# A change to a kernel

A Trainium2 kernel in raw Bass. Each change is traced through the code before it is run; then its result is given, and at the end why.

## The inputs

From the reference program:

~~~python
D_MODEL = 1024
BATCH = 1
SEQ = 2048
DEPTH = 1
DEC_BATCH = 8
DEC_SEQ = 4
PAST_LEN = 2048
PAGE_SIZE = 128
D_MIX = 1024
N_HEADS = 8
NOPE_DIM = 64
ROPE_DIM = 32
V_DIM = 64
Q_RANK = 256
KV_RANK = 128
ATT_W = N_HEADS * V_DIM
POOL_WINDOWS = (2, 4, 8, 16)
POOL_GROUPS = len(POOL_WINDOWS)
POOL_W = 256
POOL_GW = POOL_W // POOL_GROUPS
POOL_HIST = max(POOL_WINDOWS) - 1
CONV_W = D_MIX - ATT_W - POOL_W
CONV_K = 31
CONV_HIST = CONV_K - 1
IN_COLS = Q_RANK + KV_RANK + ROPE_DIM + POOL_W + 2 * CONV_W + D_MIX
SPLIT_AT = (Q_RANK,
            Q_RANK + KV_RANK,
            Q_RANK + KV_RANK + ROPE_DIM,
            Q_RANK + KV_RANK + ROPE_DIM + POOL_W,
            Q_RANK + KV_RANK + ROPE_DIM + POOL_W + 2 * CONV_W)
ATT_SCALE = (NOPE_DIM + ROPE_DIM) ** -0.5
ROPE_THETA = 10000.0
Q_BLOCK = 128
EPS = 1e-6
kernel_name = 'hymba_mla_pool_conformer_decode_step'
_drawn_inputs = setup_inputs
def setup_inputs(seed: int = 0) -> dict:
    key = jax.random.key(seed)
    ks = jax.random.split(key, 32)
    f32 = jnp.float32
    n_pages = PAST_LEN // PAGE_SIZE
    n_used = DEC_BATCH * n_pages
    n_phys = n_used + max(1, n_used // 4)
    def nrm(k, shape, scale=1.0):
        return scale * jax.random.normal(k, shape, f32)
    def gain(k, shape):
        return 1.0 + 0.1 * jax.random.normal(k, shape, f32)
    page_table = jax.random.permutation(ks[4], n_phys)[:n_used].reshape(DEC_BATCH, n_pages).astype(jnp.int32)
    return {
        'x_prompt': nrm(ks[0], (BATCH, SEQ, D_MODEL)),
        'x_sample': nrm(ks[1], (DEC_BATCH, DEC_SEQ, D_MODEL)),
        'cache_ckv': nrm(ks[2], (DEPTH, n_phys, PAGE_SIZE, KV_RANK)),
        'cache_krope': nrm(ks[3], (DEPTH, n_phys, PAGE_SIZE, ROPE_DIM)),
        'page_table': page_table,
        'state_pool': nrm(ks[5], (DEPTH, DEC_BATCH, POOL_HIST, POOL_W)),
        'state_conv': nrm(ks[6], (DEPTH, DEC_BATCH, CONV_HIST, CONV_W), 0.5),
        'norm_pre': gain(ks[7], (DEPTH, D_MODEL)),
        'w_in': nrm(ks[8], (DEPTH, D_MODEL, IN_COLS), D_MODEL ** -0.5),
        'q_norm': gain(ks[9], (DEPTH, Q_RANK)),
        'w_uq': nrm(ks[10], (DEPTH, Q_RANK, N_HEADS * (NOPE_DIM + ROPE_DIM)), Q_RANK ** -0.5),
        'kv_norm': gain(ks[11], (DEPTH, KV_RANK)),
        'w_uk': nrm(ks[12], (DEPTH, KV_RANK, N_HEADS, NOPE_DIM), KV_RANK ** -0.5),
        'w_uv': nrm(ks[13], (DEPTH, KV_RANK, N_HEADS, V_DIM), KV_RANK ** -0.5),
        'pool_w': nrm(ks[14], (DEPTH, POOL_GROUPS, POOL_GW, POOL_GW), POOL_GW ** -0.5),
        'pool_scale': gain(ks[15], (DEPTH, POOL_W)),
        'conv_dw': nrm(ks[16], (DEPTH, CONV_K, CONV_W), CONV_K ** -0.5),
        'conv_b': nrm(ks[17], (DEPTH, CONV_W), 0.02),
        'conv_ln_g': gain(ks[18], (DEPTH, CONV_W)),
        'conv_ln_b': nrm(ks[19], (DEPTH, CONV_W), 0.02),
        'conv_pw': nrm(ks[20], (DEPTH, CONV_W, CONV_W), CONV_W ** -0.5),
        'w_out': nrm(ks[21], (DEPTH, D_MIX, D_MODEL), D_MIX ** -0.5),
        'norm_post': gain(ks[22], (DEPTH, D_MODEL)),
    }
def setup_inputs(seed=0):
    import zlib
    import numpy as np
    out = dict(_drawn_inputs(seed))
    spreads = {}
    factors = {'cache_krope': 3.063, 'q_norm': 5.24, 'conv_b': 3.694, 'conv_ln_b': 6.494}
    for name, (base, spread) in spreads.items():
        noise = np.random.default_rng([zlib.crc32(name.encode()), seed]).standard_normal(out[name].shape)
        drawn = base * np.exp(spread * noise) if base else spread * noise
        out[name] = __import__('jax').numpy.asarray(drawn.astype(out[name].dtype))
    for name, factor in factors.items():
        out[name] = (out[name] * factor).astype(out[name].dtype)
    return out
~~~

## The kernel

This version passes the check below. Parts that the changes do not touch are left out, as marked.

~~~python
from contextlib import ExitStack
import concourse.bass as bass
from concourse import mybir
from concourse.alu_op_type import AluOpType as ALU
F32 = mybir.dt.float32
F32R = mybir.dt.float32r
BF16 = mybir.dt.bfloat16
I32 = mybir.dt.int32
ACT = mybir.ActivationFunctionType
AXX = mybir.AxisListType.X
P = 128
D_MODEL, D_MIX = 1024, 1024
SEQ, DEC_BATCH, DEC_SEQ = 2048, 8, 4
SAMPLES = DEC_BATCH * DEC_SEQ
HEADS, NOPE, ROPE, VDIM = 8, 64, 32, 64
HALF = ROPE // 2
Q_RANK, KV_RANK = 256, 128
POOL_W, CONV_W = 256, 256
POOL_HIST, CONV_K = 15, 31
CONV_HIST = CONV_K - 1
ATT_W = HEADS * VDIM
PAGE, N_PAGES = 128, 16
EPS = 1e-6
GROUP = 512
TILES = GROUP // P
GROUPS = SEQ // GROUP
KC = D_MODEL // P
TOK_COLS = Q_RANK + KV_RANK + ROPE
IN1 = TOK_COLS + 2 * CONV_W + POOL_W
QC, CC = Q_RANK // P, CONV_W // P
UH = POOL_HIST + 1
PASSES = ((0, 0), (1, 0), (0, 1))
# ... lines 33 to 41 left out
class Banks:
# ... lines 43 to 45 left out
        self.done = [sem(f"{name}_done{b}") for b in range(self.n)]
        self.free = [sem(f"{name}_free{b}") for b in range(self.n)]
    def count(self, it, job):
        return it * self.per + job // self.n + 1
    def wait_free(self, eng, it, job):
        eng.wait_ge(self.free[job % self.n], self.count(it, job))
        return self.t[job % self.n]
    def wait_done(self, eng, it, job):
        eng.wait_ge(self.done[job % self.n], self.count(it, job))
        return self.t[job % self.n]
def stage1(nc, a, keep):
    ctx = ExitStack()
    with ctx:
        def sb(name, shape, dt=F32):
            return ctx.enter_context(nc.sbuf_tensor(name, shape, dt))
# ... lines 61 to 64 left out
        ident, rstd_all = keep["ident"], keep["rstd_all"]
        w_in = sb("w_in", [P, 2, KC, IN1], F32R)
# ... lines 67 to 72 left out
        conv_b, inv_w = cols[:, 16:18], cols[:, 18:20]
        dw = cols[:, 20:].rearrange("p (c k) -> p c k", c=CC)
        g_kv = sb("g_kv", [P, KV_RANK])
        half, eps = sb("half", [P, 2 * TILES]), sb("eps", [P, 2 * TILES])
        zero, inv_rank = sb("zero", [P, 1]), sb("inv_rank", [P, 2 * TILES])
# ... lines 78 to 84 left out
        with nc.sbuf_tensor("stage", [P, 2, IN1], F32) as stage, nc.Block() as block:
            @block.sync
            def _(sp):
# ... lines 88 to 95 left out
            def _(act):
# ... lines 97 to 101 left out
            def _(dve):
# ... lines 103 to 114 left out
        hT = sb("hT", [P, 2, KC, GROUP], F32R)
        xtok = sb("xtok", [P, D_MODEL])
        junk = sb("junk", [P, Q_RANK], BF16)
        ssx, rx = sb("ssx", [P, TILES]), sb("rx", [P, TILES])
        ssq, rq = sb("ssq", [P, 2 * TILES]), sb("rq", [P, 2 * TILES])
        rb = sb("rb", [P, GROUP])
        zt = sb("zt", [P, TILES, TOK_COLS])
        krd = sb("krd", [P, TILES, P])
        rope4 = sb("rope4", [P, 4, TILES, HALF])
# ... lines 124 to 126 left out
        cst = sb("cst", [P, TILES, ROPE])
        sg = sb("sg", [P, GROUP])
        krt = sg
        aT = sb("aT", [P, CC, CONV_HIST + GROUP])
# ... lines 131 to 136 left out
        st6, mv, ry = sb("st6", [P, TILES, 6]), sb("mv", [P, TILES, 2]), sb("ry", [P, TILES])
        qst, kst = sb("qst", [P, 2, GROUP]), sb("kst", [P, 2, GROUP])
        aS = sb("aS", [P, CC, DEC_BATCH, CONV_HIST + DEC_SEQ])
        uS = sb("uS", [P, CC, DEC_BATCH, UH + DEC_SEQ])
        pw, plw = sb("pw", [P, CC, CONV_W]), sb("plw", [P, CC, P])
        mm = Banks(sem, "mm", [ctx.enter_context(nc.psum_tensor(f"mm{i}", [P, GROUP], F32)) for i in range(4)], 28)
        tr = Banks(sem, "tr", [ctx.enter_context(nc.psum_tensor(f"tr{i}", [P, GROUP], F32)) for i in range(2)], 6)
        cv = Banks(sem, "cv", [ctx.enter_context(nc.psum_tensor(f"cv{i}", [P, GROUP], F32)) for i in range(2)], 6)
        s = {n: sem(n) for n in (
            "const", "split", "hT_free", "xtok_ld", "xtok_free", "rx", "rx_free", "rb", "u_ld",
            "sgate", "sig", "aval", "glu", "a_free", "upool", "u_free", "conv", "z", "zt_free", "ckv_out",
            "ssq", "rq", "nrm", "kr", "krd_free", "kr_out", "hi", "pair", "krt", "krt_out", "cs_ld", "cst_ld", "cs_free",
            "qst", "kst", "d", "pool", "mv", "ry", "yn", "act", "prep", "tail_out", "rmid", "stats", "x_hi", "rstd", "vmid")}
        xt_ld = [sem(f"xt_ld{i}") for i in range(4)]
# ... lines 151 to 161 stand in the diff
                self.n, self.tiles, self.rows = (SAMPLES, 1, SAMPLES) if smp else (GROUP, TILES, P)
            def wait(self, eng, name, per, n):
                eng.wait_ge(s[name] if isinstance(name, str) else name, self.it * per + n)
            def bl(self, ap):
                return ap.rearrange("p (b l) -> p b l", l=DEC_SEQ) if self.smp else ap
        def over_groups(eng, group, tail, between=None):
            group(Group(0, False), None)
            with eng.Fori(1, GROUPS) as it:
# ... lines 170 to 172 left out
            group(Group(GROUPS, True), Group(GROUPS - 1, False))
            tail(Group(GROUPS, True))
        with nc.Block() as block:
            @block.sync
            def _(sp):
# ... lines 178 to 180 left out
                sp.dma_start(aS[:, :, :, 0:CONV_HIST], a["state_conv"]).then_inc(s["const"], 16)
                sp.dma_start(uS[:, :, :, 1:UH], a["state_pool"]).then_inc(s["const"], 16)
                def store_rest(G, uses):
                    rows = bass.ds(SEQ if G.smp else G.it * GROUP, G.n)
                    for n in uses:
                        G.wait(sp, "kst", KST, n + 1)
                        src = kst[:, n % 2, 0:G.n]
                        if n < 4:
                            dst = a["KT"][n * P:(n + 1) * P, rows]
                        elif n < 8:
                            if G.smp:
                                src = kst[0:SAMPLES, n % 2, :]
                                dst = a["V"][SEQ + (n - 4) * SAMPLES:SEQ + (n - 3) * SAMPLES, :]
                            else:
                                src = kst[:, n % 2, :]
                                dst = a["V"][bass.ds(G.it * GROUP + (n - 4) * P, P), :]
                        else:
                            dst = a["Y"][ATT_W + (n - 8) * P:ATT_W + (n - 7) * P, rows]
                        sp.dma_start(dst, src).then_inc(k_out[n % 2], 16)
                def tail(G):
                    store_rest(G, range(10, KST))
                def group(G, before):
                    it = G.it
                    first = SEQ if G.smp else it * GROUP
                    rows = bass.ds(first, G.n)
                    G.wait(sp, "cs_free", 1, 1)
# ... lines 207 to 214 stand in the diff
                    if G.smp:
                        sp.dma_start(a["ckv_s"], lat[:, 0, :]).then_inc(s["ckv_out"], 16)
                        G.wait(sp, "kr", 1, 2)
                        sp.dma_start(a["krope_s"], rot[:, 0, :]).then_inc(s["kr_out"], 16)
                    else:
# ... lines 220 to 225 stand in the diff
                        G.wait(sp, "qst", HEADS, h + 1)
                        sp.dma_start(a["QT"][h * P:(h + 1) * P, rows], qst[:, h % 2, 0:G.n]).then_inc(q_out[h % 2], 16)
                    store_rest(G, range(10))
                def histories():
                    sp.wait_ge(s["u_free"], GROUPS + 1)
                    sp.dma_start(a["pool_p"].rearrange("(c p) n -> p c n", p=P), uT[:, :, 1:UH]).then_inc(s["tail_out"], 16)
                    sp.wait_ge(s["a_free"], GROUPS + 1)
                    sp.dma_start(a["conv_p"].rearrange("(c p) n -> p c n", p=P), aT[:, :, 0:CONV_HIST]).then_inc(s["tail_out"], 16)
                over_groups(sp, group, tail, histories)
                sp.dma_start(a["pool_s"], uS[:, :, :, DEC_SEQ + 1:]).then_inc(s["tail_out"], 16)
                sp.dma_start(a["conv_s"], aS[:, :, :, DEC_SEQ:]).then_inc(s["tail_out"], 16)
                sp.wait_ge(s["tail_out"], 64)
                for name in ("ckv_out", "kr_out", "krt_out"):
                    sp.wait_ge(s[name], 16 * (GROUPS + 2))
                for i in range(2):
                    sp.wait_ge(q_out[i], 16 * (HEADS // 2 * (GROUPS + 1) + 1))
                    sp.wait_ge(k_out[i], 16 * (KST // 2 * (GROUPS + 1) + 1))
            @block.gpsimd
            def _(pool):
# ... lines 245 to 250 left out
                def load_chunk(first, k):
                    pool.dma_start(xbuf(k), a["xT"][k * P:(k + 1) * P, bass.ds(first, GROUP)]).then_inc(xt_ld[k % 4], 16)
                for k in range(4):
                    load_chunk(0, k)
                pool.memset(krd[:, :, :], 0.0).then_inc(s["prep"], 1)
                pool.memset(aT[:, :, 0:CONV_HIST], 0.0).then_inc(s["prep"], 1)
                pool.memset(uT[:, :, 0:UH], 0.0).then_inc(s["prep"], 1)
                pool.memset(uS[:, :, :, 0:1], 0.0).then_inc(s["prep"], 1)
                pool.memset(rstd_all[:, :], 0.0).then_inc(s["prep"], 1)
                pool.wait_ge(s["prep"], 5)
                pool.wait_ge(s["const"], 80)
                def rms_x(value):
                    pool.tensor_tensor(ssx[:, :], ssx[:, :], eps[:, 0:TILES], ALU.add).then_inc(s["rmid"], 1)
                    pool.wait_ge(s["rmid"], value)
                    pool.tensor_tensor(rx[:, :], ssx[:, :], half[:, 0:TILES], ALU.pow).then_inc(s["rx"], 1)
# ... lines 266 to 268 left out
                def second_parts(g):
                    for k in range(KC):
                        pool.wait_ge(s["x_hi"], g * KC + k + 1)
                        pool.tensor_tensor(hT[:, 1, k, :], xbuf(k), f32(hT[:, 0, k, :]), ALU.subtract).then_inc(s["split"], 1)
                        if k + 4 < KC:
                            pool.wait_ge(s["split"], g * KC + k + 1)
                            load_chunk(g * GROUP, k + 4)
                def inv_std(G):
                    nt, rows = G.tiles, G.rows
                    G.wait(pool, "mv", TILES, nt)
                    pool.tensor_tensor(mv[0:rows, 0:nt, 1], mv[0:rows, 0:nt, 1], eps[0:rows, 0:nt], ALU.add).then_inc(s["vmid"], 1)
                    G.wait(pool, "vmid", 1, 1)
                    pool.tensor_tensor(ry[0:rows, 0:nt], mv[0:rows, 0:nt, 1], half[0:rows, 0:nt], ALU.pow).then_inc(s["ry"], 1)
                second_parts(0)
                pool.wait_ge(s["xtok_free"], TILES)
                rms_x(1)
                def group(G, before):
                    it, n, nt, rows = G.it, G.n, G.tiles, G.rows
                    done = [0]
                    def step(ins):
                        ins.then_inc(s["pool"], 1)
                        done[0] += 1
                        G.wait(pool, "pool", POOL_OPS, done[0])
                    if not G.smp:
# ... lines 293 to 298 stand in the diff
                        v = aS[:, c, :, CONV_HIST:] if G.smp else aT[:, c, CONV_HIST:]
                        pool.tensor_tensor(v, v, G.bl(sg[:, 0:n]), ALU.mult).then_inc(s["glu"], 1)
                        if before and c == 0:
                            inv_std(before)
                    G.wait(pool, "upool", CC, CC)
                    L = UH + (DEC_SEQ if G.smp else GROUP)
                    def cut(t, c0, c1, p0, lo, hi):
                        if not G.smp:
# ... lines 307 to 311 left out
                    def both(c0, c1, f):
                        if not G.smp:
                            return [f(c0, c1)]
                        return [f(c, c + 1) for c in range(c0, c1)]
                    def add(dst, src, c0, c1, p0, lo, w):
# ... lines 317 to 331 left out
                    if not G.smp:
                        for k in (2, 3):
                            load_chunk(it * GROUP + GROUP, k)
                    for c in range(CC):
                        if G.smp:
                            part = sA[:, :, :].rearrange("p c n -> p (c n)")[:, c * DEC_BATCH * L:(c + 1) * DEC_BATCH * L].rearrange("p (b n) -> p b n", b=DEC_BATCH)[:, :, UH:]
                            last = pool.tensor_tensor(part, part, spread(inv_w[:, c:c + 1], part), ALU.mult)
                        else:
                            step(pool.tensor_tensor(sA[:, c, UH:2 * UH], sA[:, c, UH:2 * UH],
                                                    icnt[:, bass.ds(it, 1), c, :].rearrange("p o n -> p (o n)"), ALU.mult))
                            last = pool.tensor_tensor(sA[:, c, 2 * UH:L], sA[:, c, 2 * UH:L], spread(inv_w[:, c:c + 1], sA[:, c, 2 * UH:L]), ALU.mult)
                        step(last)
                    for c in range(CC):
                        pool.tensor_tensor(cut(sA, c, c + 1, 0, UH, L), cut(sA, c, c + 1, 0, UH, L), cut(u, c, c + 1, 0, UH, L),
                                           ALU.subtract).then_inc(s["d"], 1)
# ... lines 347 to 368 stand in the diff
                        G.wait(pool, "rx_free", 1, 1)
                        rms_x(it + 2)
                    assert G.smp or done[0] == POOL_OPS, done
                over_groups(pool, group, inv_std)
            @block.scalar
            def _(act):
                def load_xtok(row):
                    act.dma_start(xtok[:, :], a["x"][bass.ds(row, P), :]).then_inc(s["xtok_ld"], 16)
                def square_x(g, j):
                    act.wait_ge(s["xtok_ld"], g * (16 * TILES) + 16 * (j + 1))
                    act.activation(xtok[:, :], xtok[:, :], ACT.Square, scale=D_MODEL ** -0.5, accum_out=ssx[:, j:j + 1]).then_inc(s["xtok_free"], 1)
                    act.wait_ge(s["xtok_free"], g * TILES + j + 1)
                    if j + 1 < TILES:
                        load_xtok(g * GROUP + (j + 1) * P)
                def first_part(g, k):
                    act.wait_ge(xt_ld[k % 4], g * (4 * KC) + 16 * (k // 4 + 1))
                    act.activation(hT[:, 0, k, :], xbuf(k), ACT.Copy).then_inc(s["x_hi"], 1)
# ... lines 386 to 391 left out
                def stage_out(G, u, banks, job, rows_=P, cols_=None, **scale):
# ... lines 393 to 395 left out
                    act.activation(kst[0:rows_, u % 2, 0:w], bank[0:rows_, 0:w], ACT.Copy, **scale).then_inc(s["kst"], 1)
                    G.wait(act, "kst", KST, u + 1)
                    act.sem_inc(banks.free[job % banks.n], 1)
                def tail(G):
                    n = G.n
                    cv.wait_done(act, G.it, YB + 1)
                    for c in range(CC):
                        bank = cv.wait_done(act, G.it, YB + c)
                        act.activation(ya[:, c, 0:n], bank[:, 0:n], ACT.Silu, scale=ln_g[:, c:c + 1], bias=ln_b[:, c:c + 1]).then_inc(s["act"], 1)
                        G.wait(act, "act", CC, c + 1)
                        act.sem_inc(cv.free[(YB + c) % cv.n], 1)
                    for c in range(CC):
                        stage_out(G, 10 + c, cv, CV + c)
                def group(G, before):
# ... lines 410 to 427 stand in the diff
                        G.wait(act, "z", TILES, j + 1)
                        act.sem_inc(mm.free[(TOK0 + j) % mm.n], 1)
                        act.activation(junk[0:rows, 0:Q_RANK], zt[0:rows, j, 0:Q_RANK], ACT.Square,
                                       accum_out=ssq[0:rows, j:j + 1]).then_inc(s["ssq"], 1)
                        G.wait(act, "ssq", 2 * TILES, 2 * j + 1)
# ... lines 433 to 439 stand in the diff
                        act.activation(dst, bank[:, 0:n], ACT.Copy).then_inc(s["hi"], 1)
                    bank = tr.wait_done(act, it, T_KR)
                    G.wait(act, "krt_out", 16, 16)
                    act.activation(krt[NOPE:P, 0:n], bank[NOPE:P, 0:n], ACT.Copy).then_inc(s["krt"], 1)
                    G.wait(act, "krt", 1, 1)
                    act.sem_inc(tr.free[T_KR % tr.n], 1)
                    if not G.smp:
                        G.wait(act, "hT_free", 1, 1)
                        G.wait(act, "rx", 1, 1)
                        for k in range(6):
                            first_part(it + 1, k)
                            if k in (3, 5):
                                square_x(it + 1, k // 4)
                    for u in range(8):
                        if u < 4:
                            stage_out(G, u, mm, K0 + u)
                        else:
# ... lines 457 to 464 stand in the diff
            @block.vector
            def _(dve):
                dve.wait_ge(s["prep"], 5)
                dve.wait_ge(s["const"], 80)
                def stats(G):
                    rows = G.rows
# ... lines 471 to 475 left out
                    for j in range(G.tiles):
                        G.wait(dve, "yn", 2 * TILES, j + 1)
                        dve.sem_inc(s["stats"], 1)
                        dve.bn_aggr(mv[0:rows, j, :], st6[0:rows, j, :]).then_inc(s["mv"], 1)
                def normalise(G):
                    rows = G.rows
                    G.wait(dve, "ry", 1, 1)
                    for j in range(G.tiles):
                        v = cv.t[(YF + j // 2) % cv.n][0:rows, (j % 2) * CONV_W:(j % 2 + 1) * CONV_W]
                        dve.tensor_scalar(yn[0:rows, j, :], v, mv[0:rows, j, 0:1], ry[0:rows, j:j + 1], ALU.subtract, ALU.mult).then_inc(s["yn"], 1)
# ... lines 486 to 512 stand in the diff
                    for c in range(CC):
                        bank = mm.wait_done(dve, it, T0 + 2 * c)
                        if c:
                            G.wait(dve, "glu", CC, 1)
                        dve.tensor_tensor(sg[:, 0:n], bank[:, 0:n], rb[:, 0:n], ALU.mult).then_inc(s["sgate"], 1)
                        G.wait(dve, "sgate", CC, c + 1)
                        dve.sem_inc(mm.free[(T0 + 2 * c) % mm.n], 1)
                        if before and c:
                            normalise(before)
                        run(4 * c)
                        bank = mm.wait_done(dve, it, T0 + 2 * c + 1)
                        dst = aS[:, c, :, CONV_HIST:] if G.smp else aT[:, c, CONV_HIST:]
                        dve.tensor_tensor(dst, G.bl(bank[:, 0:n]), G.bl(rb[:, 0:n]), ALU.mult).then_inc(s["aval"], 1)
                        G.wait(dve, "aval", CC, c + 1)
                        dve.sem_inc(mm.free[(T0 + 2 * c + 1) % mm.n], 1)
                        if before and c == 0:
                            stats(before)
                        run(4)
                    G.wait(dve, "u_free", 1, 1)
                    for c in range(CC):
                        bank = mm.wait_done(dve, it, T0 + 4 + c)
                        dst = uS[:, c, :, UH:] if G.smp else uT[:, c, UH:]
# ... lines 535 to 549 stand in the diff
                        hi, lo = (cq[:, i, q, 0:n] if q < QC else ckv[:, i, 0:n] for i in range(2))
                        dve.tensor_tensor(lo, bank[:, 0:n], f32(hi), ALU.subtract).then_inc(s["pair"], 1)
                        G.wait(dve, "pair", 3, q + 1)
# ... lines 553 to 569 stand in the diff
                pe.wait_ge(s["const"], 80)
                def product(out, pairs):
                    for i, (w, x) in enumerate(pairs):
                        for q, (pw_, px) in enumerate(PASSES):
                            last = pe.matmul(out, w(pw_), x(px), start=(i == 0 and q == 0), stop=(i == len(pairs) - 1 and q == 2))
                    return last
                def to_tokens(G):
                    nt, rows = G.tiles, G.rows
                    G.wait(pe, "conv", CONV_OPS, CONV_OPS)
                    for q in range(2):
                        bank = cv.wait_free(pe, G.it, YF + q)
                        for j in (2 * q, 2 * q + 1):
                            for c in range(CC if j < nt else 0):
                                last = pe.transpose(bank[0:rows, (j % 2) * CONV_W + c * P:(j % 2) * CONV_W + (c + 1) * P],
                                                    y[:, c, j * P:j * P + rows], ident[:, :])
                        if 2 * q < nt:
                            last.then_inc(cv.done[(YF + q) % cv.n], 1)
                        else:
                            pe.sem_inc(cv.done[(YF + q) % cv.n], 1)
                def to_channels(G):
                    nt, rows = G.tiles, G.rows
                    G.wait(pe, "yn", 2 * TILES, 2 * nt)
                    for c in range(CC):
                        bank = cv.wait_free(pe, G.it, YB + c)
                        for j in range(nt):
                            last = pe.transpose(bank[:, j * P:j * P + rows], yn[0:rows, j, c * P:(c + 1) * P], ident[0:rows, 0:rows])
                        last.then_inc(cv.done[(YB + c) % cv.n], 1)
                def pointwise(G):
                    n = G.n
                    G.wait(pe, "act", CC, CC)
                    for c in range(CC):
                        bank = cv.wait_free(pe, G.it, CV + c)
                        for k in range(CC):
                            last = pe.matmul(bank[:, 0:n], pw[:, k, c * P:(c + 1) * P], ya[:, k, 0:n], start=(k == 0), stop=(k == CC - 1))
                        last.then_inc(cv.done[(CV + c) % cv.n], 1)
                def tail(G):
                    to_tokens(G)
                    to_channels(G)
# ... lines 608 to 644 stand in the diff
                            G.wait(pe, "kr", 1, 2)
                        bank = tr.wait_free(pe, it, T_CQ + q)
                        for j in range(nt):
                            src = zt[0:rows, j, q * P:(q + 1) * P] if q < 3 else krd[0:rows, j, :]
                            last = pe.transpose(bank[:, j * P:j * P + rows], src, ident[0:rows, 0:rows])
                        last.then_inc(tr.done[(T_CQ + q) % tr.n], 1)
                    pe.wait_ge(tr.done[T_KR % tr.n], tr.count(it, T_KR))
                    pe.sem_inc(s["zt_free"], 1)
                    pe.sem_inc(s["krd_free"], 1)
                    G.wait(pe, "pair", 3, 2)
                    for h in range(HEADS):
                        bank = mm.wait_free(pe, it, Q0 + h)
                        product(bank[:, 0:n], [(lambda i, k=k: w_uq[:, i, k, h * P:(h + 1) * P], lambda i, k=k: cq[:, i, k, 0:n])
                                               for k in range(QC)]).then_inc(mm.done[(Q0 + h) % mm.n], 1)
                    G.wait(pe, "pair", 3, 3)
                    for q in range(4):
                        bank = mm.wait_free(pe, it, K0 + q)
                        product(bank[:, 0:n], [(lambda i: w_uk[:, i, q * P:(q + 1) * P], lambda i: ckv[:, i, 0:n])]).then_inc(mm.done[(K0 + q) % mm.n], 1)
                    for j in range(4):
                        bank = mm.wait_free(pe, it, V0 + j)
                        t0 = 0 if G.smp else j * P
                        product(bank[0:rows, :], [(lambda i: ckv[:, i, t0:t0 + rows], lambda i: w_uv[:, i, :])]).then_inc(mm.done[(V0 + j) % mm.n], 1)
                    G.wait(pe, "d", CC, CC)
                    for c in range(CC):
                        bank = mm.wait_free(pe, it, PL0 + c)
# ... lines 670 to 675 left out
                        pe.matmul(out, plw[:, c, :], d, start=True, stop=True).then_inc(mm.done[(PL0 + c) % mm.n], 1)
                    tr.wait_free(pe, it, T_SPARE)
                    pe.sem_inc(tr.done[T_SPARE % tr.n], 1)
                    pe.sem_inc(tr.free[T_SPARE % tr.n], 1)
                over_groups(pe, group, tail)
def stage2(nc, a, keep):
    ctx = ExitStack()
    with ctx:
        def sb(name, shape, dt=F32):
            return ctx.enter_context(nc.sbuf_tensor(name, shape, dt))
        def sem(name):
            return ctx.enter_context(nc.semaphore("s2_" + name))
        ident, rden = keep["ident"], keep["rden"]
# ... lines 689 to 703 left out
        J = len(jobs)
        sc = Banks(sem, "sc", [ctx.enter_context(nc.psum_tensor(f"sc{i}", [P, GROUP], F32)) for i in range(5)], J)
        tr = Banks(sem, "tr", [ctx.enter_context(nc.psum_tensor(f"tp{i}", [P, GROUP], F32)) for i in range(2)], J)
# ... lines 707 to 717 left out
        for n, (_, g) in ends.items():
# ... lines 719 to 725 left out
        first = [(lambda i: q2[:, 0, i, :], qraw[:, :]), (lambda i: k2[0:NOPE, 0, i, :], kraw[0:NOPE, :]),
                 (lambda i: v2[:, 0, :, i * VDIM:(i + 1) * VDIM], vraw[:, :, :])]
        first = [(lambda i, b=b: k2[NOPE:P, b, i, :], kraw[NOPE:P, :]) for b in range(2)] + first
        with nc.Block() as block:
            @block.sync
            def _(sp):
# ... lines 732 to 763 left out
            def _(pool):
# ... lines 765 to 774 left out
                def split(b, before):
# ... lines 776 to 779 left out
                        pool.tensor_tensor(dst(1), src, f32(dst(0)), ALU.subtract).then_inc(s["split"], 1)
                    pool.wait_ge(s["split"], before + SP_N)
                pool.wait_ge(s["first_lo"], 5)
                pool.sem_inc(s["split"], SP_N)
# ... lines 784 to 789 left out
            def _(pe):
# ... lines 791 to 837 left out
            def _(act):
# ... lines 839 to 847 left out
                def hi(i, n):
                    hf, t, c, w, last = jobs[n]
                    bank = tr.wait_done(act, i, n)
                    if t % 4 == 0:
                        before = [e for e in ends if e < n]
# ... lines 853 to 877 left out
            def _(dve):
# ... lines 879 to 895 left out
                mxc, count = [], 0
# ... lines 897 to 928 left out
def stage3(nc, a, keep):
    ctx = ExitStack()
    with ctx:
        def sb(name, shape, dt=F32):
            return ctx.enter_context(nc.sbuf_tensor(name, shape, dt))
        def ps(name):
            return ctx.enter_context(nc.psum_tensor(name, [P, GROUP], F32))
        def sem(name):
            return ctx.enter_context(nc.semaphore("s3_" + name))
        ident = keep["ident"]
        B4 = 4
        PAST = N_PAGES * PAGE
        CH = PAST // GROUP
# ... lines 942 to 955 left out
        lat = sb("lat", [P, B4, N_PAGES, KV_RANK])
        kr = sb("kr", [P, B4, N_PAGES, ROPE])
# ... lines 958 to 983 left out
        with nc.Block() as block:
            @block.sync
            def _(sp):
# ... lines 987 to 1013 left out
            def _(pool):
# ... lines 1015 to 1042 left out
            def _(pe):
# ... lines 1044 to 1104 left out
            def _(act):
                act.wait_ge(s["zero"], 3)
                with act.Fori(0, 2) as i:
                    for c in range(CH + 1):
                        if c == 0:
                            act.wait_ge(s["nm"], i + 1)
                        src = sc[c][:, :] if c < CH else snew[:, :]
# ... lines 1112 to 1114 left out
            def _(dve):
# ... lines 1116 to 1179 left out
def stage4(nc, a, keep):
    ctx = ExitStack()
    with ctx:
        def sb(name, shape, dt=F32):
            return ctx.enter_context(nc.sbuf_tensor(name, shape, dt))
        def sem(name):
            return ctx.enter_context(nc.semaphore("s4_" + name))
        ident, rstd_all, rden = keep["ident"], keep["rstd_all"], keep["rden"]
# ... lines 1188 to 1193 left out
        half, eps = sb("half4", [P, 1]), sb("eps4", [P, 1])
        stage = sb("stage4", [P, WB, D_MODEL])
        xraw = sb("xraw", [P, 2, KC, P])
        hT = sb("hT4", [P, 2, 2, KC, P], F32R)
# ... lines 1198 to 1205 left out
        sq, rq = sb("sq4", [P, 2, 2]), sb("rq4", [P, 2, 2])
        mm = [ctx.enter_context(nc.psum_tensor(f"m4_{i}", [P, GROUP], F32)) for i in range(4)]
        tp = [ctx.enter_context(nc.psum_tensor(f"t4_{i}", [P, GROUP], F32)) for i in range(2)]
# ... lines 1209 to 1222 left out
        with nc.Block() as block:
            @block.sync
            def _(sp):
# ... lines 1226 to 1263 left out
            def _(pool):
# ... lines 1265 to 1272 left out
                def split(t, b):
                    pool.wait_ge(s["x_hi"], t + 1)
                    pool.tensor_tensor(hT[:, b, 1, :, :], xraw[:, b, :, :], f32(hT[:, b, 0, :, :]), ALU.subtract).then_inc(s["split"], 1)
# ... lines 1276 to 1300 left out
            def _(pe):
# ... lines 1302 to 1341 left out
            def _(act):
# ... lines 1343 to 1384 left out
            def _(dve):
# ... lines 1386 to 1417 left out
def build(nc, a):
    with nc.sbuf_tensor("ident", [P, P], F32) as ident, nc.sbuf_tensor("rstd_all", [P, GROUPS * TILES + 1], F32) as rstd_all:
# ... lines 1420 to 1423 left out
        with nc.sbuf_tensor("rden", [P, HEADS, GROUPS * TILES + 1], F32) as rden:
            keep["rden"] = rden
            stage2(nc, a, keep)
            with nc.sbuf_tensor("w_gate", [P, 2, KC, D_MIX], F32R) as w_gate:
# ... lines 1428 to 1432 left out
def _arrange(np, i):
# ... lines 1434 to 1452 left out
    dw = i["conv_dw"][0]
# ... lines 1454 to 1463 left out
    cos, sin = np.cos(ang).astype(f), np.sin(ang).astype(f)
# ... lines 1465 to 1515 left out
~~~

## The check

Each version is built for the chip and then run in the instruction-level simulator with its race detector on. The run must end, and the outputs must be finite and agree with the reference within bounds. A version can fail by a data race, a semaphore race, a deadlock, NaN or inf, wrong values, a read of memory that it has not written, or a refusal by the build. The simulator fills memory that was never written with NaN and refuses most reads of bytes that still belong to an earlier tile. The race detector takes semaphore waits and drains, with what follows from them, as order. Queue order serves between TensorE's matmuls and transposes, except in the row-tile case below; on another engine it does not order a compute instruction's write after an earlier compute instruction's read, whatever the distance. It also counts as data races, when nothing orders them, two engines on one PSUM bank and 32-partition quadrant, reads included; two matmuls from different row tiles of one tiling mode into one bank and quadrant; and two Pool instructions in which different Q7 cores both read or both write the same 16 partitions, the cores being counted from each operand's start partition. A wait on an engine's compute instruction covers its earlier compute instructions. Most reads of SBUF or PSUM bytes last written under another tensor's name are refused, padding included.

## Change 1, to the kernel above

~~~diff
--- before.py
+++ after.py
@@ -151,11 +151,12 @@
         q_out, k_out = ([sem(f"{n}{i}") for i in range(2)] for n in ("q_out", "k_out"))
         def xbuf(k):
             return xT[:, k % 2, :] if k % 4 < 2 else sB[:, k % 2, 0:GROUP]
-        T0, TOK0, Q0, K0, V0, PL0 = 0, 6, 10, 18, 22, 26
+        TOK0, T0, Q0, K0, V0, PL0 = 0, 4, 10, 18, 22, 26
         T_R, T_CQ, T_CKV, T_KR, T_SPARE = 0, 1, 3, 4, 5
         YF, YB, CV = 0, 2, 4
         KST = 12
         POOL_OPS, CONV_OPS = 16, CC * CONV_K
+        TAPS_OWN = 40
         class Group:
             def __init__(self, it, smp):
                 self.it, self.smp = it, smp
@@ -207,8 +208,6 @@
                     sp.dma_start(cs[:, 0:G.n], a["cs_T"][:, rows]).then_inc(s["cs_ld"], 16)
                     G.wait(sp, "kr", 1, 1)
                     sp.dma_start(cst[:, :, :], a["cs_tok"][bass.ds(GROUPS if G.smp else it, 1), :, :, :].rearrange("o p j n -> (o p) j n")).then_inc(s["cst_ld"], 16)
-                    if before:
-                        tail(before)
                     G.wait(sp, "nrm", 2 * TILES, 2 * G.tiles)
                     lat = zt[0:G.rows, 0:G.tiles, Q_RANK:Q_RANK + KV_RANK]
                     rot = krd[0:G.rows, 0:G.tiles, NOPE:NOPE + ROPE]
@@ -220,6 +219,8 @@
                         sp.dma_start(a["ckv_p"][rows, :].rearrange("(j p) n -> p j n", p=P), lat).then_inc(s["ckv_out"], 16)
                         G.wait(sp, "kr", 1, 2)
                         sp.dma_start(a["krope_p"][rows, :].rearrange("(j p) n -> p j n", p=P), rot).then_inc(s["kr_out"], 16)
+                    if before:
+                        tail(before)
                     G.wait(sp, "krt", 1, 1)
                     sp.dma_start(a["KRT"][:, rows], krt[NOPE:P, 0:G.n]).then_inc(s["krt_out"], 16)
                     for h in range(HEADS):
@@ -293,6 +294,22 @@
                         G.wait(pool, "split", KC, KC)
                         for k in range(2):
                             load_chunk(it * GROUP + GROUP, k)
+                    G.wait(pool, "ssq", 2 * TILES, 2 * nt)
+                    step(pool.tensor_tensor(ssq[0:rows, :], ssq[0:rows, :], inv_rank[0:rows, :], ALU.mult))
+                    step(pool.tensor_tensor(ssq[0:rows, :], ssq[0:rows, :], eps[0:rows, :], ALU.add))
+                    pool.tensor_tensor(rq[0:rows, :], ssq[0:rows, :], half[0:rows, :], ALU.pow).then_inc(s["rq"], 1)
+                    G.wait(pool, "krd_free", 1, 1)
+                    G.wait(pool, "kr_out", 16, 16)
+                    x1, x2 = (zt[0:rows, 0:nt, TOK_COLS - ROPE + o:TOK_COLS - ROPE + o + HALF] for o in (0, HALF))
+                    G.wait(pool, "cst_ld", 16, 16)
+                    tab = cst[0:rows, 0:nt, :]
+                    cos, sin = tab[:, :, 0:HALF], tab[:, :, HALF:]
+                    for q, (xx, t) in enumerate(((x1, cos), (x2, sin), (x1, sin), (x2, cos))):
+                        step(pool.tensor_tensor(rope4[0:rows, q, 0:nt, :], xx, t, ALU.mult))
+                    for o in (NOPE, NOPE + ROPE):
+                        pool.tensor_tensor(krd[0:rows, 0:nt, o:o + HALF], rope4[0:rows, 0, 0:nt, :], rope4[0:rows, 1, 0:nt, :], ALU.subtract)
+                        last = pool.tensor_tensor(krd[0:rows, 0:nt, o + HALF:o + ROPE], rope4[0:rows, 2, 0:nt, :], rope4[0:rows, 3, 0:nt, :], ALU.add)
+                    last.then_inc(s["kr"], 1)
                     for c in range(CC):
                         G.wait(pool, "sig", CC, c + 1)
                         G.wait(pool, "aval", CC, c + 1)
@@ -347,22 +364,6 @@
                     G.wait(pool, "d", CC, CC)
                     if not G.smp:
                         copy(uT[:, :, 1:UH], uT[:, :, GROUP + 1:]).then_inc(s["u_free"], 1)
-                    G.wait(pool, "ssq", 2 * TILES, 2 * nt)
-                    step(pool.tensor_tensor(ssq[0:rows, :], ssq[0:rows, :], inv_rank[0:rows, :], ALU.mult))
-                    step(pool.tensor_tensor(ssq[0:rows, :], ssq[0:rows, :], eps[0:rows, :], ALU.add))
-                    pool.tensor_tensor(rq[0:rows, :], ssq[0:rows, :], half[0:rows, :], ALU.pow).then_inc(s["rq"], 1)
-                    G.wait(pool, "krd_free", 1, 1)
-                    G.wait(pool, "kr_out", 16, 16)
-                    x1, x2 = (zt[0:rows, 0:nt, TOK_COLS - ROPE + o:TOK_COLS - ROPE + o + HALF] for o in (0, HALF))
-                    G.wait(pool, "cst_ld", 16, 16)
-                    tab = cst[0:rows, 0:nt, :]
-                    cos, sin = tab[:, :, 0:HALF], tab[:, :, HALF:]
-                    for q, (xx, t) in enumerate(((x1, cos), (x2, sin), (x1, sin), (x2, cos))):
-                        step(pool.tensor_tensor(rope4[0:rows, q, 0:nt, :], xx, t, ALU.mult))
-                    for o in (NOPE, NOPE + ROPE):
-                        pool.tensor_tensor(krd[0:rows, 0:nt, o:o + HALF], rope4[0:rows, 0, 0:nt, :], rope4[0:rows, 1, 0:nt, :], ALU.subtract)
-                        last = pool.tensor_tensor(krd[0:rows, 0:nt, o + HALF:o + ROPE], rope4[0:rows, 2, 0:nt, :], rope4[0:rows, 3, 0:nt, :], ALU.add)
-                    last.then_inc(s["kr"], 1)
                     if not G.smp:
                         second_parts(it + 1)
                         G.wait(pool, "xtok_free", TILES, 2 * TILES)
@@ -410,18 +411,9 @@
                     it, n, nt, rows = G.it, G.n, G.tiles, G.rows
                     if not G.smp:
                         load_xtok(it * GROUP + GROUP)
-                    bank = tr.wait_done(act, it, T_R)
-                    act.activation(rb[:, 0:n], bank[:, 0:n], ACT.Copy).then_inc(s["rb"], 1)
-                    G.wait(act, "rb", 1, 1)
-                    act.sem_inc(tr.free[T_R], 1)
-                    act.activation(rstd_all[0:rows, bass.ds(GROUPS * TILES if G.smp else it * TILES, nt)], rx[0:rows, 0:nt], ACT.Copy)
-                    for c in range(CC):
-                        G.wait(act, "sgate", CC, c + 1)
-                        act.activation(sg[:, 0:n], sg[:, 0:n], ACT.Sigmoid).then_inc(s["sig"], 1)
-                    if before:
-                        tail(before)
                     G.wait(act, "zt_free", 1, 1)
                     G.wait(act, "ckv_out", 16, 16)
+                    G.wait(act, "rx", 1, 1)
                     for j in range(nt):
                         bank = mm.wait_done(act, it, TOK0 + j)
                         act.activation(zt[0:rows, j, :], bank[0:rows, 0:TOK_COLS], ACT.Copy, scale=rx[0:rows, j:j + 1]).then_inc(s["z"], 1)
@@ -433,7 +425,17 @@
                         act.activation(junk[0:rows, 0:KV_RANK], zt[0:rows, j, Q_RANK:Q_RANK + KV_RANK], ACT.Square,
                                        accum_out=ssq[0:rows, TILES + j:TILES + j + 1]).then_inc(s["ssq"], 1)
                         G.wait(act, "ssq", 2 * TILES, 2 * j + 2)
+                    bank = tr.wait_done(act, it, T_R)
+                    act.activation(rb[:, 0:n], bank[:, 0:n], ACT.Copy).then_inc(s["rb"], 1)
+                    G.wait(act, "rb", 1, 1)
+                    act.sem_inc(tr.free[T_R], 1)
+                    act.activation(rstd_all[0:rows, bass.ds(GROUPS * TILES if G.smp else it * TILES, nt)], rx[0:rows, 0:nt], ACT.Copy)
                     act.sem_inc(s["rx_free"], 1)
+                    for c in range(CC):
+                        G.wait(act, "sgate", CC, c + 1)
+                        act.activation(sg[:, 0:n], sg[:, 0:n], ACT.Sigmoid).then_inc(s["sig"], 1)
+                    if before:
+                        tail(before)
                     for q in range(3):
                         bank = tr.wait_done(act, it, T_CQ + q)
                         dst = cq[:, 0, q, 0:n] if q < QC else ckv[:, 0, 0:n]
@@ -457,8 +459,8 @@
                             stage_out(G, u, mm, V0 + u - 4, rows, ATT_W)
                         if not G.smp and u < 2:
                             first_part(it + 1, 6 + u)
-                        if not G.smp and u in (2, 5):
-                            square_x(it + 1, 2 + u // 4)
+                        if not G.smp and u in (4, 7):
+                            square_x(it + 1, 1 + u // 4 + u // 7)
                     for c in range(CC):
                         stage_out(G, 8 + c, mm, PL0 + c, scale=pool_s[:, c:c + 1])
                 over_groups(act, group, tail)
@@ -486,27 +488,39 @@
                     G.wait(dve, "yn", 2 * TILES, 2 * G.tiles)
                     for q in range(2):
                         dve.sem_inc(cv.free[(YF + q) % cv.n], 1)
+                def taps(G, first, stop):
+                    for m in range(first, stop):
+                        c, k = divmod(m, CONV_K)
+                        if k == 0:
+                            G.wait(dve, "glu", CC, c + 1)
+                        src = aS[:, c, :, k:k + DEC_SEQ] if G.smp else aT[:, c, k:k + GROUP]
+                        out = G.bl(y[:, c, 0:G.n])
+                        if k == 0:
+                            dve.tensor_scalar(out, src, dw[:, c, 0:1], conv_b[:, c:c + 1], ALU.mult, ALU.add).then_inc(s["conv"], 1)
+                        else:
+                            G.wait(dve, "conv", CONV_OPS, m)
+                            dve.scalar_tensor_tensor(out, src, dw[:, c, k:k + 1], out, ALU.mult, ALU.add).then_inc(s["conv"], 1)
                 def tail(G):
+                    taps(G, TAPS_OWN, CONV_OPS)
                     stats(G)
                     normalise(G)
                 def group(G, before):
                     it, n, nt, rows = G.it, G.n, G.tiles, G.rows
-                    def taps():
-                        for c in range(CC):
-                            G.wait(dve, "glu", CC, c + 1)
-                            for k in range(CONV_K):
-                                src = aS[:, c, :, k:k + DEC_SEQ] if G.smp else aT[:, c, k:k + GROUP]
-                                out = G.bl(y[:, c, 0:n])
-                                if k == 0:
-                                    dve.tensor_scalar(out, src, dw[:, c, 0:1], conv_b[:, c:c + 1], ALU.mult, ALU.add).then_inc(s["conv"], 1)
-                                else:
-                                    G.wait(dve, "conv", CONV_OPS, c * CONV_K + k)
-                                    dve.scalar_tensor_tensor(out, src, dw[:, c, k:k + 1], out, ALU.mult, ALU.add).then_inc(s["conv"], 1)
-                                yield
-                    tap = taps()
+                    if before:
+                        taps(before, TAPS_OWN, CONV_OPS)
+                        before.wait(dve, "conv", CONV_OPS, CONV_OPS)
+                        dve.tensor_copy(aT[:, :, 0:CONV_HIST], aT[:, :, GROUP:]).then_inc(s["a_free"], 1)
+                    ran = [0]
                     def run(count):
-                        for _ in range(count):
-                            next(tap, None)
+                        taps(G, ran[0], min(ran[0] + count, TAPS_OWN))
+                        ran[0] = min(ran[0] + count, TAPS_OWN)
+                    G.wait(dve, "rq", 1, 1)
+                    for j in range(nt):
+                        G.wait(dve, "z", TILES, j + 1)
+                        lat = zt[0:rows, j, 0:Q_RANK]
+                        dve.tensor_scalar(lat, lat, rq[0:rows, j:j + 1], None, ALU.mult).then_inc(s["nrm"], 1)
+                        lat = zt[0:rows, j, Q_RANK:Q_RANK + KV_RANK]
+                        dve.scalar_tensor_tensor(lat, lat, rq[0:rows, TILES + j:TILES + j + 1], g_kv[0:rows, :], ALU.mult, ALU.mult).then_inc(s["nrm"], 1)
                     G.wait(dve, "rb", 1, 1)
                     G.wait(dve, "a_free", 1, 1)
                     G.wait(dve, "krt_out", 16, 16)
@@ -535,15 +549,7 @@
                         dve.tensor_tensor(dst, G.bl(bank[:, 0:n]), G.bl(rb[:, 0:n]), ALU.mult).then_inc(s["upool"], 1)
                         G.wait(dve, "upool", CC, c + 1)
                         dve.sem_inc(mm.free[(T0 + 4 + c) % mm.n], 1)
-                        run(10 if c == 0 else 0)
-                    run(26)
-                    G.wait(dve, "rq", 1, 1)
-                    for j in range(nt):
-                        G.wait(dve, "z", TILES, j + 1)
-                        lat = zt[0:rows, j, 0:Q_RANK]
-                        dve.tensor_scalar(lat, lat, rq[0:rows, j:j + 1], None, ALU.mult).then_inc(s["nrm"], 1)
-                        lat = zt[0:rows, j, Q_RANK:Q_RANK + KV_RANK]
-                        dve.scalar_tensor_tensor(lat, lat, rq[0:rows, TILES + j:TILES + j + 1], g_kv[0:rows, :], ALU.mult, ALU.mult).then_inc(s["nrm"], 1)
+                        run(6)
                     for q in range(3):
                         G.wait(dve, "hi", 3, q + 1)
                         bank = tr.t[(T_CQ + q) % tr.n]
@@ -553,17 +559,14 @@
                         dve.sem_inc(tr.free[(T_CQ + q) % tr.n], 1)
                     G.wait(dve, "cs_ld", 16, 16)
                     for h in range(HEADS):
-                        run(2)
+                        run(1)
                         bank = mm.wait_done(dve, it, Q0 + h)
                         G.wait(dve, q_out[h % 2], 16 * HEADS // 2, 16 * (h // 2 + 1))
                         dve.tensor_tensor(qst[:, h % 2, 0:n], bank[:, 0:n], cs[:, 0:n], ALU.mult).then_inc(s["qst"], 1)
                         G.wait(dve, "qst", HEADS, h + 1)
                         dve.sem_inc(mm.free[(Q0 + h) % mm.n], 1)
                     dve.sem_inc(s["cs_free"], 1)
-                    run(CONV_OPS)
-                    G.wait(dve, "conv", CONV_OPS, CONV_OPS)
-                    if not G.smp:
-                        dve.tensor_copy(aT[:, :, 0:CONV_HIST], aT[:, :, GROUP:]).then_inc(s["a_free"], 1)
+                    run(TAPS_OWN)
                 over_groups(dve, group, tail)
             @block.tensor
             def _(pe):
@@ -608,37 +611,37 @@
                     pointwise(G)
                 def group(G, before):
                     it, n, nt, rows = G.it, G.n, G.tiles, G.rows
+                    for j in range(nt):
+                        bank = mm.wait_free(pe, it, TOK0 + j)
+                        t0 = j * P
+                        for k in range(KC):
+                            if j == 0:
+                                G.wait(pe, "split", KC, k + 1)
+                            for q, (pw_, px) in enumerate(PASSES):
+                                last = pe.matmul(bank[0:rows, 0:TOK_COLS], hT[:, pw_, k, t0:t0 + rows], w_in[:, px, k, 0:TOK_COLS],
+                                                 start=(k == 0 and q == 0), stop=(k == KC - 1 and q == 2))
+                        last.then_inc(mm.done[(TOK0 + j) % mm.n], 1)
+                    for j in range(nt, TILES):
+                        mm.wait_free(pe, it, TOK0 + j)
+                        pe.sem_inc(mm.done[(TOK0 + j) % mm.n], 1)
+                        pe.sem_inc(mm.free[(TOK0 + j) % mm.n], 1)
+                    G.wait(pe, "rx", 1, 1)
+                    bank = tr.wait_free(pe, it, T_R)
+                    for j in range(nt):
+                        last = pe.transpose(bank[:, j * P:j * P + rows], rx[0:rows, j:j + 1].broadcast_to([rows, P]), ident[0:rows, 0:rows])
+                    last.then_inc(tr.done[T_R], 1)
                     for b in range(6):
                         bank = mm.wait_free(pe, it, T0 + b)
                         for k in range(KC):
-                            if b == 0:
-                                G.wait(pe, "split", KC, k + 1)
                             c0 = TOK_COLS + b * P
                             for q, (pw_, px) in enumerate(PASSES):
                                 last = pe.matmul(bank[:, 0:n], w_in[:, pw_, k, c0:c0 + P], hT[:, px, k, 0:n],
                                                  start=(k == 0 and q == 0), stop=(k == KC - 1 and q == 2))
                         last.then_inc(mm.done[(T0 + b) % mm.n], 1)
-                        if b == 0:
-                            G.wait(pe, "rx", 1, 1)
-                            bank = tr.wait_free(pe, it, T_R)
-                            for j in range(nt):
-                                last = pe.transpose(bank[:, j * P:j * P + rows], rx[0:rows, j:j + 1].broadcast_to([rows, P]), ident[0:rows, 0:rows])
-                            last.then_inc(tr.done[T_R], 1)
                         if before and b in (1, 3, 4):
                             {1: to_tokens, 3: to_channels, 4: pointwise}[b](before)
-                    for j in range(nt):
-                        bank = mm.wait_free(pe, it, TOK0 + j)
-                        t0 = j * P
-                        last = product(bank[0:rows, 0:TOK_COLS], [
-                            (lambda i, k=k: hT[:, i, k, t0:t0 + rows], lambda i, k=k: w_in[:, i, k, 0:TOK_COLS]) for k in range(KC)])
-                        last.then_inc(mm.done[(TOK0 + j) % mm.n], 1)
-                        if j == nt - 1:
-                            pe.wait_ge(mm.done[(TOK0 + j) % mm.n], mm.count(it, TOK0 + j))
-                            pe.sem_inc(s["hT_free"], 1)
-                    for j in range(nt, TILES):
-                        mm.wait_free(pe, it, TOK0 + j)
-                        pe.sem_inc(mm.done[(TOK0 + j) % mm.n], 1)
-                        pe.sem_inc(mm.free[(TOK0 + j) % mm.n], 1)
+                    pe.wait_ge(mm.done[(T0 + 5) % mm.n], mm.count(it, T0 + 5))
+                    pe.sem_inc(s["hT_free"], 1)
                     G.wait(pe, "nrm", 2 * TILES, 2 * nt)
                     for q in range(4):
                         if q == 3:
~~~

### Trace

**Step 1. Hunks in order.**
- Constants: `TOK0` 6→0, `T0` 0→4, new `TAPS_OWN = 40`. Affects `mm` bank numbering.
- SP: `tail(before)` moves after the latent and krope stores. Touches `kst`, `k_out`.
- Pool: the `ssq`/`rq`/rope/`kr` block moves from after the pool work to before the `glu` loop. Touches `ssq`, `rq`, `rope4`, `krd`.
- ACT: token evacuation comes first; `rb`, `rstd_all`, `rx_free`, the sigmoids and `tail(before)` come later; a wait on `rx` is added.
- ACT: `square_x` moves to u = 4 and 7.
- DVE: `taps` becomes ranged; 22 taps and the `aT` history copy move into the next group; normalisation goes first; fewer `run` calls.
- PE: token matmuls first, then T_R, then six T0 jobs, then `hT_free`.

**Step 2. `mm` banks.** `TOK0+j` is jobs 0..3 on banks 0..3. `T0+b` is jobs 4..9 on banks 0,1,2,3,0,1. `Q0` begins at job 10, bank 2. `count` is `it*7 + job//4 + 1`, and PE issues jobs in ascending number. In the sample group, j = 1..3 do `wait_free`, then increment `done` and `free` themselves, so job 5 on bank 1 sees `free` at `it*7+2`. Numbering closes.

**Step 3. SP order.** Could the later `tail(before)` starve anyone? It waits for `kst` uses 11 and 12 of the previous group, produced by ACT `tail(before)`. That needs PE `pointwise(before)` at b = 4, DVE `normalise(before)`, Pool `inv_std(before)` after `glu` c = 0, and the ACT sigmoid. None of these waits on an SP store that follows `tail(before)` in this group. For `nrm`, which SP waits for first, the chain is PE tokens, ACT `z`/`ssq`, Pool `rq`, DVE. Pool needs `cst_ld` only after `rq`, for the rope products, and SP issues it earlier. No cycle shows.

**Step 4. History on DVE.** Group `it` waits `a_free` ≥ it+1. With the starting credit in unprinted lines, copies for before = 0..3 occur at the starts of groups 1..4, so group 4 (samples) sees 5 and `histories` also gets `GROUPS + 1`. Taps 40..61 of `before` start at c = 1, k = 9, wait `conv` at 62·it+m, and the copy waits for 62. Source `GROUP:` and destination `0:30` do not overlap. The new group's `aT` writes come after the `a_free` wait.

**Step 5. Is `y` overwritten before PE has transposed it?** In group G, `run(4*c)` at c = 0 runs nothing. `stats(before)` precedes `run(4)`; its wait on `cv` lies in lines 471 to 475, left out. Not claimed as a fault. PE `to_tokens(before)` waits for all 62 taps of `before`, which DVE completes first thing in the group.

**Step 6. Early `rx_free`.** `act.sem_inc(s["rx_free"], 1)` now directly follows the `rstd_all` activation reading `rx`, with no wait between. May Pool overwrite `rx` early? Before `rms_x(it + 2)` Pool also waits `xtok_free` at `TILES, 2 * TILES`, posted by the later ACT instruction `square_x(it+1, 3)`. A wait on an engine's compute instruction covers its earlier compute instructions, so that read is ordered. Closed by the `xtok_free` wait. PE's read of `rx` is ordered through T_R and `rb`.

**Step 7. `square_x`.** k = 3 gives j 0, k = 5 gives j 1; u = 4 gives 1+1+0 = 2; u = 7 gives 1+1+1 = 3. Four tiles, in order.

**Step 8. Moved `kr`: what did its old place order?** `krt = sg` is one buffer. Its accesses by DVE, ACT and Pool within a group are:
- DVE writes `sg` twice (`sgate`).
- ACT applies Sigmoid in place (`sig`).
- Pool reads it: `pool.tensor_tensor(v, v, G.bl(sg[:, 0:n]), ALU.mult).then_inc(s["glu"], 1)`.
- ACT then writes `krt[NOPE:P, 0:n]`, partitions 64..127 of the same bytes.

The ACT write must follow Pool's `glu` for c = 1. Formerly `kr` was posted after the `glu` loop, PE waited `kr` 2 before the T_KR transpose, and ACT waited `tr` done for T_KR. That gave the order. Now `last.then_inc(s["kr"], 1)` comes before the `glu` loop, so that chain no longer covers the read.

**Step 9. Does another path carry `glu` = 2 to ACT?** Take group 0 (`before` is None).
- ACT's own waits between sigmoid c = 1 and the `krt` write: `tr` done for jobs 1, 2, 3, 4 and `krt_out` at 16·it+16, which concerns the previous group's store. None is posted by Pool after `glu` 2.
- PE before T_KR: `nrm`, `kr`, and `wait_free` on `tr`. For job 4, bank 0, the last free comes from DVE after `pair` q = 1.
- DVE before that `pair`: `glu` at 1 only (`if c: G.wait(dve, "glu", CC, 1)`), `u_free` from the previous group, `hi` from ACT. Do the taps wait `glu` 2? That occurs at m = 31. Runs so far: c = 0 gives 0+4, c = 1 gives 4+4, total 12; two `run(6)` give 24. Taps 0..23 all have c = 0, so only `glu` 1 is waited for. In the old code `run(26)` also passed 31 by this point.
- The `run(1)` per head reaches tap 31 only at the eighth head, after all three `pair` steps; nothing ACT waits for before `krt` depends on it.

So Pool's c = 1 read of `sg` and ACT's write of `krt` are unordered in group 0.

**Step 10. Middle and last groups.** With `before` set, ACT `tail(before)` lies between. It needs `cv` done for YB, hence `yn`, hence `ry`. Pool posts `ry` in `inv_std(before)` at c == 0, ahead of `glu` c = 1. PE `pointwise(before)` is no better. The gap remains in groups 1..4; in the samples only 32 columns overlap.

**Step 11. Remaining places.** `zt` reads by rope follow `ssq`, which covers `z`. `rb` rewriting follows T_R's `tr` free, behind DVE's earlier reads. The Pool step count is unchanged, only reordered. No new operand breaks an engine rule: Pool touches SBUF only.

**Step 12. Weighing.** The surviving fault is a write after read across Pool and ACT on `sg`/`krt`, partitions 64..127, present from the first group. The Trainium skill's overview says engines are independent and meet only through semaphores, and none joins these two. No deadlock was found ahead of it. Values might survive by timing, since Pool usually runs `glu` well before T_KR is ready, but the detector goes by ordering. The forecast is a data race.

Verdict before the run: it fails with a data race (chance of passing: 6 in 100).

### Result

The version failed with a data race.

~~~text
RaceCondition: Single-core race (core 0)
WRITE(sg) without proper synchronization with prior op READ(sg) which is Pool instruction #43, but this WRITE is only synchronized with Pool instructions through #42.
Prior Instruction I-561 :  PL TensorTensor wait:S[s1_aval]>=2 out=[dt.float32@aT_set+572:[[1084, 128], [1, 512]]] in=[dt.float32@aT_set+572:[[1084, 128], [1, 512]], dt.float32@sg_set:[[512, 128], [1, 512]]] op=AluOpType.mult  update:S[s1_glu]++1
Current Instruction I-987 : ACT Activation wait:S[s1_krt_out]>=16 out=[dt.float32@sg_set+32768:[[512, 64], [1, 512]]] in=[dt.float32@tr0_set+32768:[[512, 64], [1, 512]], 0, 1, 0] func=ActivationFunctionType.Copy  update:S[s1_krt]++1
~~~

## Trying a fix

Steps 8 and 9 already found this fault. Pool #43, waiting `s1_aval` ≥ 2, is the c = 1 `glu` product reading `sg`. ACT I-987 writes `krt` over it, ordered only through Pool #42. ACT needs its own wait for `glu` at `CC`, which leaves the early `kr` in place.

~~~diff
--- before.py
+++ after.py
@@ -443,4 +443,5 @@
                     bank = tr.wait_done(act, it, T_KR)
                     G.wait(act, "krt_out", 16, 16)
+                    G.wait(act, "glu", CC, CC)
                     act.activation(krt[NOPE:P, 0:n], bank[NOPE:P, 0:n], ACT.Copy).then_inc(s["krt"], 1)
                     G.wait(act, "krt", 1, 1)
~~~

`glu` rises twice in every group, the samples included, so the wait asks for 2·it+2 and covers both Pool reads of `sg`. Pool's second product needs `sig`, `aval` and, with `before`, the statistics chain; ACT has posted its sigmoids and run `tail(before)` earlier, so no cycle appears. The next group's `sg` write follows through `krt_out`. What remains is a second fault behind this one, in the moved `rx_free`, the taps or left-out lines. Chance of passing: 82 in 100.

The patched version passed the check.

The patched version passed, so the check finds the `sg` to `krt` order complete in every group, the samples included; it was not run on a chip. The patch cures the fault and adds only the order that was missing. It gives up the freedom of the `krt` copy, and of ACT's work after it, to start before Pool's second product. The early `kr` and the other hunks stay; none was tested alone.

## Why change 1 failed

`krt = sg` gives one buffer two uses. Before the change, Pool posted `kr` after the `glu` loop, and PE's `G.wait(pe, "kr", 1, 2)` before the T_KR transpose carried that order to ACT.

The deciding rule, from the check's text and the message, is that a write needs a path of waits after an earlier read on another engine. The Trainium skill's overview says engines synchronise only through semaphores and calls unsynced access a real hazard, so a chip has the same unordered overwrite; wrong data there is possible (not run).

The trace in hindsight. The trace's forecast was right, and by the true cause. Steps 8 and 9 decided it, and a recount of the taps in step 9 agrees. The failing run settles the pair only for the group reported; it stopped before the later groups of step 10. Step 5 left its point open on unprinted lines, and step 4 leaned on a starting credit in them; both said so. The patched version differs from the failing one by a single wait, so its pass settles the doubts of steps 3 to 7 and 11 for the patched version in the simulator.

To carry over. When a block that posts a semaphore moves ahead of other work on its engine, list the earlier-covered accesses that waiters relied on, especially where two names such as `krt` and `sg` share a buffer.
